# A change to a kernel

A Trainium2 kernel in Tile. Each change is traced through the code before it is run; then its result is given, and at the end why.

## The inputs

From the reference program:

~~~python
D_MODEL = 1024
BATCH = 1
SEQ = 256
DEPTH = 2
N_MIXERS = 2
N_MAMBA = (DEPTH + 1) // 2
N_MOBA = DEPTH // 2
SSM_EXPAND = 2
SSM_D_INNER = SSM_EXPAND * D_MODEL
SSM_HEAD_DIM = 64
SSM_HEADS = SSM_D_INNER // SSM_HEAD_DIM
SSM_GROUPS = 8
SSM_HEADS_PER_GROUP = SSM_HEADS // SSM_GROUPS
SSM_STATE = 128
SSM_CONV = 4
SSM_CHUNK = 256
SSM_CONV_DIM = SSM_D_INNER + 2 * SSM_GROUPS * SSM_STATE
SSM_IN_DIM = SSM_D_INNER + SSM_CONV_DIM + SSM_HEADS
ATTN_HEAD_DIM = 64
ATTN_HEADS = D_MODEL // ATTN_HEAD_DIM
MOBA_BLOCK = 256
MOBA_TOPK = 3
MOBA_Q_CHUNK = 16
ALIBI_MAX_BIAS = 8.0
D_FF = 2816
RMS_EPS = 1e-6
kernel_name = "hybrid_mamba2_moba_macaron_adaln"
_drawn_inputs = setup_inputs
def setup_inputs(seed: int = 0) -> dict:
    key = jax.random.key(seed)
    ks = jax.random.split(key, 24)
    f32 = jnp.float32
    def nrm(k, shape, s):
        return jax.random.normal(k, shape, f32) * s
    x = nrm(ks[0], (BATCH, SEQ, D_MODEL), 1.0)
    c = nrm(ks[1], (BATCH, D_MODEL), 1.0)
    norm_g = 1.0 + nrm(ks[2], (DEPTH, 3, D_MODEL), 0.05)
    mod_w = nrm(ks[3], (DEPTH, 3, D_MODEL, 3 * D_MODEL), 0.5 * D_MODEL ** -0.5)
    mod_b = nrm(ks[4], (DEPTH, 3, 3 * D_MODEL), 0.02)
    ffn_w_gate = nrm(ks[5], (DEPTH, 2, D_MODEL, D_FF), D_MODEL ** -0.5)
    ffn_w_up = nrm(ks[6], (DEPTH, 2, D_MODEL, D_FF), D_MODEL ** -0.5)
    ffn_w_down = nrm(ks[7], (DEPTH, 2, D_FF, D_MODEL), D_FF ** -0.5)
    ssm_w_in = nrm(ks[8], (N_MAMBA, D_MODEL, SSM_IN_DIM), D_MODEL ** -0.5)
    ssm_conv_w = nrm(ks[9], (N_MAMBA, SSM_CONV, 1, SSM_CONV_DIM), SSM_CONV ** -0.5)
    ssm_conv_b = nrm(ks[10], (N_MAMBA, SSM_CONV_DIM), 0.02)
    dt0 = jnp.exp(jax.random.uniform(ks[11], (N_MAMBA, SSM_HEADS), f32,
                                     math.log(1e-3), math.log(1e-1)))
    ssm_dt_bias = dt0 + jnp.log(-jnp.expm1(-dt0))
    ssm_a_log = jnp.log(jax.random.uniform(ks[12], (N_MAMBA, SSM_HEADS), f32, 1.0, 16.0))
    ssm_d = 1.0 + nrm(ks[13], (N_MAMBA, SSM_HEADS), 0.05)
    ssm_norm_w = 1.0 + nrm(ks[14], (N_MAMBA, SSM_D_INNER), 0.05)
    ssm_w_out = nrm(ks[15], (N_MAMBA, SSM_D_INNER, D_MODEL), SSM_D_INNER ** -0.5)
    attn_w_qkv = nrm(ks[16], (N_MOBA, D_MODEL, 3 * D_MODEL), D_MODEL ** -0.5)
    attn_w_out = nrm(ks[17], (N_MOBA, D_MODEL, D_MODEL), D_MODEL ** -0.5)
    final_norm_g = 1.0 + nrm(ks[18], (D_MODEL,), 0.05)
    return {"x": x, "c": c, "norm_g": norm_g, "mod_w": mod_w, "mod_b": mod_b,
            "ffn_w_gate": ffn_w_gate, "ffn_w_up": ffn_w_up, "ffn_w_down": ffn_w_down,
            "ssm_w_in": ssm_w_in, "ssm_conv_w": ssm_conv_w, "ssm_conv_b": ssm_conv_b,
            "ssm_dt_bias": ssm_dt_bias, "ssm_a_log": ssm_a_log, "ssm_d": ssm_d,
            "ssm_norm_w": ssm_norm_w, "ssm_w_out": ssm_w_out,
            "attn_w_qkv": attn_w_qkv, "attn_w_out": attn_w_out,
            "final_norm_g": final_norm_g}
def setup_inputs(seed=0):
    import zlib
    import numpy as np
    out = dict(_drawn_inputs(seed))
    spreads = {}
    factors = {'ssm_conv_b': 7.684, 'ssm_d': 6.236, 'ssm_norm_w': 3.751}
    for name, (base, spread) in spreads.items():
        noise = np.random.default_rng([zlib.crc32(name.encode()), seed]).standard_normal(out[name].shape)
        drawn = base * np.exp(spread * noise) if base else spread * noise
        out[name] = __import__('jax').numpy.asarray(drawn.astype(out[name].dtype))
    for name, factor in factors.items():
        out[name] = (out[name] * factor).astype(out[name].dtype)
    return out
~~~

## The kernel

This version passes the check below. Parts that the changes do not touch are left out, as marked.

~~~python
from contextlib import ExitStack
import concourse.bass as bass
import concourse.tile as tile
from concourse import mybir
from concourse._compat import with_exitstack
F32 = mybir.dt.float32
F32R = mybir.dt.float32r
BF = mybir.dt.bfloat16
AF = mybir.ActivationFunctionType
OP = mybir.AluOpType
D = 1024
L = 256
NK = D // 128
D_FF = 2816
NM = D_FF // 128
D_IN = 2048
HEADS_M = 32
HEADS_A = 16
EPS = 1e-6
BIG = 1e30
UW = 2048
LAG_A, LAG_B = 3, 6
LATE = {0: 2, 1: 2, 2: 1}
SUB = 8
N_RAW, N_SUB, N_MOD = 3, 6, 5
SUM_AT, ROWS_AT = 12, 20
ON_DVE = 2
PRIO = 400
AHEAD = 5
POOL_PART = (8, 11, 8, 8, 8, 8)
def ffn_units(start_up):
    units = []
    m0 = 0
    if start_up:
        m0 = 8
        for k in range(NK):
            units.append([(s, k, m) for m in range(m0) for s in ("g", "u")])
    for m in range(m0, NM):
        units.append([(s, k, m) for k in range(NK) for s in ("g", "u")])
    if not start_up:
        units[:2] = head_units(*units[:2])
    down = [("d", k, m) for m in range(NK) for k in range(NM)]
    units += [down[i:i + 16] for i in range(0, len(down), 16)]
    return units
HEAD = [(n, k, s) for n in range(2) for k in range(NK - 1) for s in range(2)]
HEAD += [(n, NK - 1, s) for n in range(2) for s in range(2)]
def head_units(a, b):
    both = [(a, b)[n][2 * k + s] for n, k, s in HEAD]
    return [both[:16], both[16:]]
def pair_unit(name, a, b):
    return [(name, k, m) for k in range(NK) for m in (a, b)]
Z0, X0, B0, C0, DT0 = 0, 16, 32, 40, 48
def mamba_units():
    units, tags = [], []
    def add(tag, blocks):
        tags.append(tag)
        units.append(blocks)
    add(("z", 0), pair_unit("i", Z0, Z0 + 1))
    add(("z", 1), pair_unit("i", Z0 + 2, Z0 + 3))
    add(("dt", 0), [("i", k, DT0) for k in range(NK)])
    for g in range(8):
        add(("bc", g), pair_unit("i", B0 + g, C0 + g))
        add(("x", g), pair_unit("i", X0 + 2 * g, X0 + 2 * g + 1))
        if g >= 2:
            add(("z", g), pair_unit("i", Z0 + 2 * g, Z0 + 2 * g + 1))
    out = [("o", k, m) for k in range(8) for m in range(NK)]
    out += [("o", k, m) for m in range(NK) for k in range(8, 16)]
    for i in range(8):
        add(("o", i), out[16 * i:16 * i + 16])
    units[:2] = head_units(*units[:2])
    return units, tags
def attn_units():
    units, tags = [], []
    def add(tag, blocks):
        tags.append(tag)
        units.append(blocks)
    add(("qk", 0), pair_unit("q", 0, 8))
    add(("qk", 1), pair_unit("q", 1, 9))
    for h in range(2):
        for kh in range(2):
# ... lines 81 to 88 left out
    units[:2] = head_units(*units[:2])
    return units, tags
M_UNITS, M_TAGS = mamba_units()
A_UNITS, A_TAGS = attn_units()
PHASES = [ffn_units(True), M_UNITS, ffn_units(False), ffn_units(False), A_UNITS, ffn_units(False)]
BASE = [sum(len(p) for p in PHASES[:i]) for i in range(len(PHASES))]
ALL_UNITS = [u for p in PHASES for u in p]
WIDTH = [128 * len(u) for u in ALL_UNITS]
OFFSET = [128 * sum(WIDTH[:i]) for i in range(len(WIDTH))]
SUBS = [(i, h) for i, u in enumerate(ALL_UNITS) for h in range(len(u) // SUB)]
SUB0 = [SUBS.index((i, 0)) for i in range(len(ALL_UNITS))]
PHASE_OF = [p for p in range(len(PHASES)) for _ in PHASES[p]]
WINDOWS = ((11, 31, 32), (BASE[1] + 4, BASE[1] + 28, 16), (BASE[2] + 6, BASE[2] + 27, 40),
           (BASE[3] + 6, BASE[3] + 27, 36), (BASE[4] + 5, BASE[4] + 9, 4))
def stream_order():
    items = []
    for j in range(6):
        for d in range(NK):
            items.append((j, 16 + d))
            if j < 5:
                items.append((j + 1, 8 + d))
        if j < 5:
            items += [(j + 1, d) for d in range(NK)]
    at = []
    for first, last, count in WINDOWS:
        at += [first + (last - first) * n / count for n in range(count)]
    assert len(at) == len(items) == 128
    order = []
    n = 0
    for i in range(len(ALL_UNITS)):
        if i < NK:
            order += [("m", 0, 8 + i)] * (i < 2) + [("m", 0, i)] + [("m", 0, 9 + i)] * (1 <= i < NK - 1)
        order.append(("w", i))
        while n < len(items) and at[n] <= i + 1:
            order.append(("m",) + items[n])
            n += 1
    assert n == len(items)
    return order
ORDER = stream_order()
LOADS = [it for i in range(NK) for it in (("m", 0, 8 + i), ("m", 0, i), ("w", i))]
LOADS += ORDER[3 * NK:3 * NK + 2] + [("c",)] + ORDER[3 * NK + 2:]
SLOT = {it: n % N_MOD for n, it in enumerate(it for it in LOADS if it[0] == "m")}
V_C, V_MB, V_NG = 0, 8, 32
V_CW, V_CB, V_SN, V_FG, V_DS, V_DT, V_AL = 200, 328, 360, 376, 384, 400, 401
V_COLS = 433
# ... lines 134 to 136 left out
def hybrid_trunk(ctx, tc, w, mod, xt, vec, const, out, dbg=None):
    nc = tc.nc
    pool = ctx.enter_context(tc.tile_pool(name="main", bufs=1))
    psp = ctx.enter_context(tc.tile_pool(name="psum", bufs=1, space=bass.MemoryType.PSUM))
    mm, act, dve, gps = nc.tensor, nc.scalar, nc.vector, nc.gpsimd
    raw = [pool.tile([128, UW], F32, name=f"raw{i}") for i in range(N_RAW)]
    hi = [pool.tile([128, 128 * SUB], F32R, name=f"hi{i}") for i in range(N_SUB)]
    lo = [pool.tile([128, 128 * SUB], F32R, name=f"lo{i}") for i in range(N_SUB)]
    mraw = [pool.tile([128, D], F32, name=f"mraw{i}") for i in range(N_MOD)]
    junk = pool.tile([128, D], BF, name="junk")
    x = pool.tile([128, NK, L], F32, name="x")
    X = pool.tile([128, NK, 2, L + 2], F32R, name="X")
    XH, XL = X[:, :, 0, :], X[:, :, 1, :]
    cb = pool.tile([128, D], F32, name="cb")
    V = pool.tile([128, V_COLS], F32, name="V")
    ident = pool.tile([128, 128], F32, name="ident")
    ones = pool.tile([128, 2], F32, name="ones")
    mask = pool.tile([128, 384], F32, name="mask")
    dist = pool.tile([128, 384], F32, name="dist")
    osel = pool.tile([128, 32], F32, name="osel")
    sel = pool.tile([128, 32], F32R, name="sel")
    b1 = pool.tile([128, 48], F32, name="b1")
    MV = pool.tile([128, 6, 3, NK], F32, name="MV")
    acc = pool.tile([128, 6, 24], F32, name="acc")
    ssq = pool.tile([128, L], F32, name="ssq")
    ssq2 = pool.tile([128, L], F32, name="ssq2")
    sqt = [pool.tile([128, L], F32, name=f"sq{i}") for i in range(2)]
    ut = [pool.tile([128, L], F32, name=f"ut{i}") for i in range(3)]
    rb = pool.tile([128, L], F32, name="rb")
    sm = pool.tile([128, 16], F32, name="sm")
    eps = pool.tile([128, 1], F32, name="eps")
    SC = pool.tile([128, 4], F32, name="SC")
    banks = [psp.tile([128, 512], F32, name=f"bank{i}") for i in range(8)]
    st = Core()
    st.bank = 0
    st.ut = 0
    st.sq = 0
    st.held = set()
    def bank(hold=False):
        while True:
            n = st.bank % 8
            st.bank += 1
            if n not in st.held:
                break
        if hold:
            st.held.add(n)
        return banks[n]
    def utmp():
        st.ut += 1
        return ut[(st.ut - 1) % 3]
    def sqtmp():
        st.sq += 1
        return sqt[(st.sq - 1) % 2]
    def tap(name, ap):
        if dbg is not None:
            dbg(nc, name, ap)
    st.d = st.p = st.m = st.mdma = st.w = st.wdma = st.s = 0
    st.cur = -1
    st.on_mod = None
    st.sub = None
    st.known = set()
    st.hook = st.pending = None
    st.u = {}
    st.ahead = 2
    def issue(last=len(LOADS)):
        while st.d < last:
            it = LOADS[st.d]
            if it[0] == "c":
                constants()
            elif it[0] == "w":
                i = it[1]
                if st.wdma - st.w >= N_RAW:
                    return
                wd = WIDTH[i]
                cut = 2 if i < NK else 1
                for h in range(cut):
                    n = wd // cut
                    nc.sync.dma_start(raw[i % N_RAW][:, n * h:n * h + n],
                                      bass.AP(tensor=w.tensor, offset=OFFSET[i] + n * h, ap=[[wd, 128], [1, n]]))
                st.wdma += 1
            else:
                if st.mdma - st.m >= N_MOD - 1:
                    return
                n = it[1] * 24 + it[2]
                nc.sync.dma_start(mraw[SLOT[it]],
# ... lines 222 to 224 left out
    def constants():
        nc.sync.dma_start(V[:, V_MB + 32:], vec[:, V_MB + 32:])
        nc.sync.dma_start(mask, const[:, 128:512])
        nc.sync.dma_start(osel, const[:, 512:544])
        nc.sync.dma_start(dist, const[:, 544:928])
        dve.tensor_scalar(b1[:, 8:].rearrange("p (a b) -> p a b", a=5),
                          V[:, V_MB + 32:V_CW].rearrange("p (a b) -> p a b", a=5)[:, :, 8:16], 1.0, None, op0=OP.add)
    def split(q):
        i, half = SUBS[q]
        wd = 128 * SUB
        r, h, l = raw[i % N_RAW][:, half * wd:half * wd + wd], hi[q % N_SUB], lo[q % N_SUB]
        act.activation(h, r, AF.Copy)
        if st.pending:
            st.pending()
            st.pending = None
        c = wd * POOL_PART[PHASE_OF[i]] // 16
        gps.tensor_sub(l[:, :c], r[:, :c], h[:, :c].bitcast(F32))
        ins = dve.tensor_sub(l[:, c:wd], r[:, c:wd], h[:, c:wd].bitcast(F32)).ins
        if i >= NK:
            st.sub = ins
    def modulation(j, c):
        a = acc[:, j, c:c + 1]
        ins = dve.scalar_tensor_tensor(junk, mraw[SLOT["m", j, c]], 1.0, cb, op0=OP.mult, op1=OP.mult, accum_out=a).ins
        if st.sub:
            tc.add_manual_dep(ins, st.sub.name, mybir.DependencyInfo(
                mybir.DependencyClass.NoSync, mybir.DependencyReason.DATA), reason="not before the splits that it follows")
        k = c % 8
        o = MV[:, j, c // 8, k:k + 1]
        b = V[:, V_MB + 32 * j + c:V_MB + 32 * j + c + 1]
        if c < 8:
            dve.tensor_scalar(o, a, b, None, op0=OP.add)
        elif c < 16:
            dve.tensor_scalar(o, a, b1[:, 8 * j + k:8 * j + k + 1],
                              V[:, V_NG + 32 * j + k:V_NG + 32 * j + k + 1], op0=OP.add, op1=OP.mult)
        else:
            dve.tensor_scalar(o, a, b, 1.0 if j % 3 == 1 else 0.5, op0=OP.add, op1=OP.mult)
        st.m += 1
        st.known.add((j, c))
        if st.on_mod:
            st.on_mod(j, c)
    def pump(q):
        q = min(q, len(SUBS) - 1)
        issue()
        while st.s <= q:
            it = ORDER[st.p]
            if it[0] == "m":
                modulation(it[1], it[2])
                st.p += 1
            else:
                split(st.s)
                last = SUBS[st.s][1] == len(ALL_UNITS[it[1]]) // SUB - 1
                st.s += 1
                if last:
# ... lines 278 to 280 left out
    def weights(i, b, n=1):
        q = SUB0[i] + b // SUB
        if q != st.cur:
            st.cur = q
            if st.hook and st.hook[0] == i and b == SUB:
                st.hook[1]()
            st.ahead = min(AHEAD, st.ahead + 1) if i >= NK else st.ahead
            pump(q + st.ahead)
        c = 128 * (b % SUB)
        return hi[q % N_SUB][:, c:c + 128 * n], lo[q % N_SUB][:, c:c + 128 * n]
    def prod(ps, i, b, xh, xl, start, stop):
        h, l = weights(i, b)
        mm.matmul(ps, h, xh, start=start, stop=False, skip_group_check=True)
        mm.matmul(ps, h, xl, start=False, stop=False, skip_group_check=True)
        mm.matmul(ps, l, xh, start=False, stop=stop, skip_group_check=True)
    def prod2(ps, i, b, x2, start, stop):
        h, l = weights(i, b)
        mm.matmul(ps, h, x2, start=start, stop=False, skip_group_check=True)
        mm.matmul(ps[:, :L], l, x2[:, 0, :], start=False, stop=stop, skip_group_check=True)
    def rstd_sum(parts, n):
        ps = bank()
        for e, s in enumerate(parts):
            for t in range(2):
                mm.matmul(ps[:, t:t + 1], s[:, 128 * t:128 * t + 128], ones[:, 0:1], start=e == 0 and t == 0,
                          stop=e == len(parts) - 1, skip_group_check=True)
        v, q, r, t = (sm[:, 2 * i:2 * i + 2] for i in range(4))
        act.activation(q, ps[:, 0:2], AF.Sqrt, scale=1.0 / n, bias=eps)
        dve.tensor_scalar(v, ps[:, 0:2], 1.0 / n, EPS, op0=OP.mult, op1=OP.add)
        dve.reciprocal(r, q)
        dve.scalar_tensor_tensor(t, r, -0.5, r, op0=OP.mult, op1=OP.mult)
        dve.tensor_mul(t, t, v)
        dve.scalar_tensor_tensor(r, t, 1.5, r, op0=OP.add, op1=OP.mult)
        return r
    def rstd_rows(r, first=False):
        ps = bank()
        for t in range(2):
            mm.transpose(ps[:, 128 * t:128 * t + 128], r[:, t:t + 1].to_broadcast([128, 128]), ident)
        if first:
            act.activation(rb, ps[:, :L], AF.Copy)
            return
        dve.tensor_copy(rb, ps[:, :L])
    def add_sq(src, first, last, total, rest):
        s = total if first else rest if last else sqtmp()
        act.activation(s, src, AF.Square)
        if not first and not last:
            gps.tensor_add(total, total, s)
    def make_x(j):
        S = MV[:, j, 0, :]
# ... lines 329 to 340 left out
    def pre_x(j, k):
        assert (j, 8 + k) in st.known
        A = MV[:, j, 1, k:k + 1]
        act.activation(XH[:, k, :L], x[:, k, :], AF.Copy, scale=A)
        dve.scalar_tensor_tensor(XL[:, k, :L], x[:, k, :], A, XH[:, k, :L].bitcast(F32),
                                 op0=OP.mult, op1=OP.subtract)
    def pre_shift(j):
        assert all((j, k) in st.known for k in range(NK))
        S = MV[:, j, 0, :]
        sb = S[:, :, None].to_broadcast([128, NK, 2])
        act.activation(XH[:, :, L:L + 2], sb, AF.Copy)
        dve.tensor_sub(XL[:, :, L:L + 2], sb, XH[:, :, L:L + 2].bitcast(F32))
    def update(j, d, ps, row=None, more=None):
        with tc.high_priority(offset=PRIO):
            assert (j, 16 + d) in st.known
            g = MV[:, j, 2, d:d + 1]
            if row is not None:
                t = utmp()
                dve.tensor_mul(t, ps, row)
                ps = t
            dve.scalar_tensor_tensor(x[:, d, :], ps, g, x[:, d, :], op0=OP.mult, op1=OP.add)
            if more is not None:
                dve.scalar_tensor_tensor(x[:, d, :], more, g, x[:, d, :], op0=OP.mult, op1=OP.add)
            add_sq(x[:, d, :], d == 0, d == NK - 1, ssq, ssq2)
            if j < 5:
                pre_x(j + 1, d)
            else:
                act.activation(x[:, d, :], x[:, d, :], AF.Copy, scale=V[:, V_FG + d:V_FG + d + 1])
    def head(j, i, evac, table):
        pss = [(bank(), bank()) for n in range(2)]
        done = 0
        steps = None
        for b, (n, k, s) in enumerate(HEAD):
            if b == SUM_AT:
                r = rstd_sum((ssq, ssq2), D)
            if b == ROWS_AT:
                rstd_rows(r)
                preload(table)
                steps = make_x(j)
            prod(pss[n][s][:, :L + 2], i + b // 16, b % 16, XH[:, k, :], XL[:, k, :], k == 0, k == NK - 1)
            if n == 1 and s == 1 and steps and k < NK - 1:
                while done <= k:
                    next(steps)
                    done += 1
        for _ in steps:
            pass
        for n in range(2):
            evac(n, *pss[n])
    def shift_cols(pa, pb, n):
        c = SC[:, 2 * n:2 * n + 2]
        dve.tensor_copy(c[:, 0:1], pa[:, L:L + 1])
        dve.tensor_copy(c[:, 1:2], pb[:, L:L + 1])
        return c
    def preload(f, pin=True):
        ins = act.activation(sm[:, 14:15], sm[:, 15:16], f)
        if pin:
            tc.keep_in_program_order(ins)
    def ffn(j, p):
        i0 = BASE[p]
        with tc.tile_pool(name=f"ffn{p}", bufs=1) as fp:
            H = fp.tile([128, NM, 2, L], F32R, name="H")
            HH, HL = H[:, :, 0, :], H[:, :, 1, :]
            sg = [fp.tile([128, L], F32, name=f"sg{n}") for n in range(2)]
            hh = [fp.tile([128, L], F32, name=f"hh{n}") for n in range(2)]
            ga = [fp.tile([128, L], F32, name=f"ga{n}") for n in range(2)]
            gb = [fp.tile([128, L], F32, name=f"gb{n}") for n in range(2)]
            n0 = [0]
            def finish(m, s, up, add):
                h = hh[m % 2]
                if add is None:
                    dve.tensor_mul(h, s, up)
                else:
                    dve.scalar_tensor_tensor(h, up, add, s, op0=OP.add, op1=OP.mult)
                act.activation(HH[:, m, :], h, AF.Copy)
                gps.tensor_sub(HL[:, m, :], h, HH[:, m, :].bitcast(F32))
            def evac(m, ps):
                s = sg[m % 2]
                act.activation(s, ps[:, :L], AF.Silu)
                finish(m, s, ps[:, L:], None)
            def evac2(m, pa, pb):
                s, a, b = sg[m % 2], ga[m % 2], gb[m % 2]
                act.activation(a, pa[:, L:], AF.Copy)
                act.activation(b, pb[:, L:], AF.Copy)
                dve.tensor_add(a, a, pa[:, :L])
                dve.tensor_add(b, b, pb[:, :L])
                act.activation(s, a, AF.Silu)
                finish(m, s, b, None)
            def evac_head(m, pa, pb):
                c = shift_cols(pa, pb, m)
                s, a, b = sg[m % 2], utmp(), utmp()
                dve.tensor_mul(a, pa[:, :L], rb)
                act.activation(s, a, AF.Silu, bias=c[:, 0:1])
                dve.tensor_mul(b, pb[:, :L], rb)
                finish(m, s, b, c[:, 1:2])
# ... lines 435 to 471 left out
    def mamba(j, p):
        i0 = BASE[p]
        with tc.tile_pool(name="mamba", bufs=1) as fp:
            GH = fp.tile([128, 16, L], F32R, name="GH")
            GL = fp.tile([128, 16, L], F32R, name="GL")
            sz = [fp.tile([128, 2, L], F32, name=f"sz{n}") for n in range(3)]
            xs = [fp.tile([128, 2, L], F32, name=f"xs{n}") for n in range(2)]
            bc = [fp.tile([128, 2, L], F32, name=f"bc{n}") for n in range(2)]
            cv = fp.tile([128, 2, L], F32, name="cv")
            th = fp.tile([128, 2, L], F32, name="th")
            cbm = fp.tile([128, 384], F32, name="cbm")
            wt = fp.tile([128, 4, 384], F32, name="wt")
            xd = [fp.tile([128, 2, 2, 128], F32, name=f"xd{n}") for n in range(2)]
            yt = fp.tile([128, 2, L], F32, name="yt")
            ssy = fp.tile([128, L], F32, name="ssy")
            ssy2 = fp.tile([128, L], F32, name="ssy2")
            ac = fp.tile([128, L], F32R, name="ac")
            dtT = fp.tile([128, L], F32, name="dtT")
            dq = fp.tile([128, 2, 32], F32, name="dq")
            nac = fp.tile([128, 2, 32], F32, name="nac")
            pac = fp.tile([128, 2, 32], F32, name="pac")
            dw = [fp.tile([128, 2, 32], F32, name=f"dw{n}") for n in range(4)]
            na = fp.tile([128, 32], F32, name="na")
            ac2 = fp.tile([128, 2, 64], F32, name="ac2")
            ahi = fp.tile([128, 2, 32], F32R, name="ahi")
            dsq = fp.tile([128, 16], F32, name="dsq")
            def silu2(dst, v, t):
                dve.scalar_tensor_tensor(dst, t, 1.0, v, op0=OP.add, op1=OP.mult)
            def evac_z(g, zs, h):
                act.activation(th, zs, AF.Tanh, scale=0.5)
                dst = sz[g % 3]
                soon(h + 1, silu2, dst, zs, th)
            def head_z(n, pa, pb):
                c = shift_cols(pa, pb, n)
                for s, ps in enumerate((pa, pb)):
                    t = utmp()
                    dve.tensor_mul(t, ps[:, :L], rb)
                    act.activation(sz[n][:, s, :], t, AF.Identity, bias=c[:, s:s + 1])
                act.activation(th, sz[n], AF.Tanh, scale=0.5)
                silu2(sz[n], sz[n], th)
            def conv(chs, ps, dst, h):
                o = cv
                for c, ch in enumerate(chs):
                    wc = V_CW + 4 * ch
                    act.activation(o[:, c, :], ps[:, c, :], AF.Identity, scale=V[:, wc + 3:wc + 4],
                                   bias=V[:, V_CB + ch:V_CB + ch + 1])
                for c, ch in enumerate(chs):
                    wc = V_CW + 4 * ch
                    for s in (1, 2, 3):
                        dve.scalar_tensor_tensor(o[:, c, s:], ps[:, c, :L - s], V[:, wc + 3 - s:wc + 4 - s],
                                                 o[:, c, s:], op0=OP.mult, op1=OP.add)
                def rest():
                    act.activation(th, o, AF.Tanh, scale=0.5)
                    silu2(dst, o, th)
                soon(h + 1, rest)
            def dt_first(ps):
                act.activation(dtT, ps, AF.Identity, bias=V[:, V_DT:V_DT + 1])
                tap("dtT", dtT)
            def dt_second():
                tc.keep_in_program_order(act.activation(na, V[:, V_AL:V_AL + 32], AF.Exp))
                act.activation(sel, osel, AF.Copy)
                gps.memset(ac.bitcast(F32), 0.0)
                dve.tensor_scalar(dsq, V[:, V_DS:V_DS + 16], 0.25, None, op0=OP.mult)
                ps = bank()
                pv = ps[:, :256].rearrange("p (t f) -> p t f", t=2)
                for t in range(2):
                    mm.transpose(pv[:, t, :], dtT[:, 128 * t:128 * t + 128], ident)
                v, e, s, q = dw
                dve.tensor_copy(v, pv[:, :, :32])
                act.activation(e, v, AF.Abs)
                act.activation(e, e, AF.Exp, scale=-1.0)
                dve.tensor_scalar(s, e, 2.0, None, op0=OP.add)
                dve.reciprocal(s, s)
# ... lines 545 to 550 left out
                dve.scalar_tensor_tensor(v, v, 0.0, e, op0=OP.max, op1=OP.add)
                act.activation(dq, v, AF.Copy, scale=0.25)
                for t in range(2):
                    dve.scalar_tensor_tensor(s[:, t, :], v[:, t, :], -4.0, na, op0=OP.mult, op1=OP.mult)
                tap("dt", v)
                tap("da", s)
            def dt_third():
                s = dw[2]
                ps = bank()
                pv = ps[:, :64].rearrange("p (t f) -> p t f", t=2)
                mm.matmul(pv[:, 0, :], mask[:, :128], s[:, 0, :], start=True, stop=True)
                mm.matmul(pv[:, 1, :], mask[:, :128], s[:, 1, :], start=True, stop=False)
                mm.matmul(pv[:, 1, :], mask[:, 128:256], s[:, 0, :], start=False, stop=True)
                dve.tensor_scalar(nac, pv, -1.0, None, op0=OP.mult)
                dve.tensor_copy(pac, pv)
                act.activation(ahi, pv, AF.Copy)
                dve.tensor_copy(ac2[:, :, :32], ahi.bitcast(F32))
                dve.tensor_sub(ac2[:, :, 32:], pv, ahi.bitcast(F32))
            def dt_fourth():
                ps = bank()
                for t in range(2):
                    mm.transpose(ps[:64, 128 * t:128 * t + 128], ac2[:, t, :], ident)
                act.activation(ac[:64, :], ps[:64, :L], AF.Copy)
                tap("ac", ac)
            def ssd_a(g, h0):
                b, c = bc[g % 2][:, 0, :], bc[g % 2][:, 1, :]
                ps = bank()
                mm.matmul(ps[:, :256], b[:, :128], c, start=True, stop=True)
                mm.matmul(ps[:, 256:384], b[:, 128:], c[:, 128:], start=True, stop=True)
                pa = (bank(), bank())
                for r in range(4):
                    h = 4 * g + r
                    mm.matmul(pa[r // 2][:, L * (r % 2):L * (r % 2) + L],
                              sel[:, h:h + 1].to_broadcast([128, 128]), ac, start=True, stop=True)
                pt = bank()
                for c in range(2):
                    for t in range(2):
                        mm.transpose(pt[:, 256 * c + 128 * t:256 * c + 128 * t + 128],
                                     xs[g % 2][:, c, 128 * t:128 * t + 128], ident)
                dve.tensor_mul(cbm, ps[:, :384], mask)
                for q in range(2):
                    for r in (2 * q, 2 * q + 1):
                        h = 4 * g + r
                        a = pa[q][:, L * (r % 2):L * (r % 2) + L]
                        for t, o, e in ((0, wt[:, r, :256], a), (1, wt[:, r, 256:], a[:, 128:])):
                            if r < ON_DVE:
                                dve.tensor_scalar(o, e, nac[:, t, h:h + 1], 0.0, op0=OP.add, op1=OP.min)
                            else:
                                act.activation(o, e, AF.Relu, bias=pac[:, t, h:h + 1], scale=-1.0)
                act.activation(wt[:, ON_DVE:, :], wt[:, ON_DVE:, :], AF.Exp, scale=-1.0)
                if ON_DVE:
                    act.activation(wt[:, :ON_DVE, :], wt[:, :ON_DVE, :], AF.Exp)
                for c in range(2):
                    for t in range(2):
                        h = 4 * g + 2 * c
                        dve.tensor_mul(xd[g % 2][:, c, t, :].rearrange("p (h f) -> p h f", h=2),
                                       pt[:, 256 * c + 128 * t:256 * c + 128 * t + 128]
                                       .rearrange("p (h f) -> p h f", h=2),
                                       dq[:, t, h:h + 2, None].to_broadcast([128, 2, 64]))
                def weigh():
                    for r in range(4):
                        (dve, gps)[r % 2].tensor_mul(wt[:, r, :], wt[:, r, :], cbm)
                at(h0 + 1, weigh)
            def ssd_b(g, h0):
                ps = bank()
                for c in range(2):
                    o = ps[:, L * c:L * c + L]
                    for t in range(2):
                        for h in range(2):
                            q = o[64 * h:64 * h + 64]
                            mm.matmul(q if t == 0 else q[:, 128:], xd[g % 2][:, c, t, 64 * h:64 * h + 64],
                                      wt[:, 2 * c + h, 256 * t:256 * t + (256 if t == 0 else 128)],
                                      start=t == 0, stop=t == 1, skip_group_check=True)
                gg = sz[g % 3]
                for c in range(2):
                    n = 2 * g + c
                    dve.scalar_tensor_tensor(yt[:, c, :], xs[g % 2][:, c, :], dsq[:, n:n + 1],
                                             ps[:, L * c:L * c + L], op0=OP.mult, op1=OP.add)
                    gps.tensor_mul(gg[:, c, :], gg[:, c, :], yt[:, c, :])
                def parts():
                    for c in range(2):
                        n = 2 * g + c
                        act.activation(GH[:, n, :], gg[:, c, :], AF.Copy, scale=V[:, V_SN + n:V_SN + n + 1])
                    for c in range(2):
                        n = 2 * g + c
                        add_sq(gg[:, c, :], n == 0, n == 15, ssy, ssy2)
                    for c in range(2):
                        n = 2 * g + c
                        dve.scalar_tensor_tensor(GL[:, n, :], gg[:, c, :], V[:, V_SN + n:V_SN + n + 1],
                                                 GH[:, n, :].bitcast(F32), op0=OP.mult, op1=OP.subtract)
                at(h0 + 1, parts)
                tap(f"y{g}", yt)
                tap(f"g{g}", gg)
            when = {}
            def at(h, f, *args):
                when.setdefault(h, []).append((f, args))
            def soon(h, f, *args):
                when.setdefault(h, []).insert(0, (f, args))
            def hook(h):
                for f, args in when.pop(h, []):
                    f(*args)
            head(j, i0, head_z, AF.Exp)
            n_o0 = M_TAGS.index(("o", 0))
            for n, (kind, g) in enumerate(M_TAGS):
                h = 2 * n + 1 + LATE.get(g, 0)
                if kind == "x":
                    at(h + LAG_B, ssd_b, g, h + LAG_B)
                elif kind == "dt":
                    at(2 * n + 2, dt_second)
                    at(2 * n + 7, dt_third)
                    at(2 * n + 9, dt_fourth)
            for n, (kind, g) in enumerate(M_TAGS):
                h = 2 * n + 1 + LATE.get(g, 0)
                if kind == "x":
                    at(h + LAG_A, ssd_a, g, h + LAG_A)
            rows = {}
            at(2 * n_o0 + 6, lambda: rows.setdefault("r", rstd_sum((ssy, ssy2), D_IN)))
            at(2 * n_o0 + 7, lambda: rstd_rows(rows["r"]))
            acc_b = []
            for n, (kind, g) in enumerate(M_TAGS):
                if n < 2:
                    continue
                i = i0 + n
                if kind != "dt":
                    st.hook = (i, lambda h=2 * n: hook(h))
                if kind == "dt":
                    ps = bank()
                    for k in range(NK):
                        prod(ps[:, :L], i, k, XH[:, k, :L], XL[:, k, :L], k == 0, k == NK - 1)
                    dt_first(ps[:, :L])
                elif kind == "o":
                    if g == 0:
                        acc_b = [bank(True) for _ in range(4)]
                    if g == 4:
                        preload(AF.Sqrt)
                        pre_shift(j + 1)
                    for b in range(16):
                        _, k, m = ALL_UNITS[i][b]
                        o = acc_b[m % 4][:, L * (m // 4):L * (m // 4) + L]
                        prod(o, i, b, GH[:, k, :], GL[:, k, :], k == 0 and m < 4, k == 15)
                        if k == 15:
                            update(j, m, o, rb)
                else:
                    ps = bank()
                    for k in range(NK):
                        for s in range(2):
                            prod(ps[:, L * s:L * s + L], i, 2 * k + s, XH[:, k, :L], XL[:, k, :L],
                                 k == 0 and s == 0, k == NK - 1)
                    hook(2 * n + 1)
                    pv = ps.rearrange("p (c t) -> p c t", c=2)
                    if kind == "z":
                        evac_z(g, pv, 2 * n + 1)
                    elif kind == "bc":
                        conv((16 + g, 24 + g), pv, bc[g % 2], 2 * n + 1)
                    else:
                        conv((2 * g, 2 * g + 1), pv, xs[g % 2], 2 * n + 1)
                hook(2 * n + 1)
            assert not when, when
            st.held.clear()
        tap("x1", x)
    def attention(j, p):
        i0 = BASE[p]
        with tc.tile_pool(name="attn", bufs=1) as fp:
            OH = fp.tile([128, NK, L], F32R, name="OH")
            OL = fp.tile([128, NK, L], F32R, name="OL")
            VT = fp.tile([128, 2, D], F32, name="VT")
            qz = [[fp.tile([128, L], F32, name=f"qz{n}{h}") for h in range(2)] for n in range(2)]
            kt = [fp.tile([128, L], F32, name=f"kt{n}") for n in range(2)]
            bh = [fp.tile([128, 384], F32, name=f"bh{n}") for n in range(2)]
            pt_ = [fp.tile([128, 384], F32, name=f"p{n}") for n in range(4)]
            pT = [fp.tile([128, 384], F32, name=f"pT{n}") for n in range(4)]
            am = [fp.tile([128, 8], F32, name=f"am{n}") for n in range(4)]
            qv = fp.tile([128, 2, L], F32, name="qv")
            for n in range(2):
                gps.memset(qz[n][0][64:], 0.0)
                gps.memset(qz[n][1][:64], 0.0)
            def evac_qk(c, q, k):
                n = c % 2
                act.activation(qz[n][0][:64], q[:64], AF.Copy, scale=0.125)
                act.activation(qz[n][1][64:], q[64:], AF.Copy, scale=0.125)
                if k is not None:
                    act.activation(kt[n], k, AF.Copy)
            def head_qk(n, pa, pb):
                c = shift_cols(pa, pb, n)
                for s, ps in enumerate((pa, pb)):
                    t = utmp()
                    dve.tensor_mul(t, ps[:, :L], rb)
                    act.activation(qv[:, 0, :] if s == 0 else kt[n], t, AF.Identity, bias=c[:, s:s + 1])
                evac_qk(n, qv[:, 0, :], None)
            sp = {}
            TILES = (slice(0, 128), slice(128, 384))
            def att_a(c):
                n = c % 2
                pss = []
                for s in range(2):
                    h = 2 * c + s
                    gps.tensor_scalar(bh[s], dist, -(2.0 ** (-8.0 * (h + 1) / HEADS_A)), None, op0=OP.mult)
                    ps = bank()
                    pss.append(ps)
                    mm.matmul(ps[:, :128], qz[n][s][:, :128], kt[n][:, :128], start=True, stop=True)
                    mm.matmul(ps[:, 128:384], qz[n][s][:, 128:], kt[n], start=True, stop=True)
                for s in range(2):
                    z = (2 * c + s) % 4
                    P, a = pt_[z], am[z]
                    for t, sl in enumerate(TILES):
                        dve.tensor_tensor_reduce(P[:, sl], pss[s][:, sl], bh[s][:, sl], op0=OP.add, op1=OP.max,
                                                 scale=1.0, scalar=-3e38, accum_out=a[:, t:t + 1])
                    dve.tensor_scalar(a[:, 2:4], a[:, 0:2], -1.0, None, op0=OP.mult)
                    for t, sl in enumerate(TILES):
                        act.activation(P[:, sl], P[:, sl], AF.Exp, bias=a[:, 2 + t:3 + t],
                                       accum_out=a[:, 4 + t:5 + t])
            def att_n(c):
                for s in range(2):
                    z = (2 * c + s) % 4
                    P, a = pt_[z], am[z]
                    dve.reciprocal(a[:, 6:8], a[:, 4:6])
                    for t, sl in enumerate(TILES):
                        dve.tensor_scalar(P[:, sl], P[:, sl], a[:, 6 + t:7 + t], None, op0=OP.mult)
            def att_b(c):
                for s in range(2):
                    z = (2 * c + s) % 4
                    P = pt_[z]
                    ps = bank()
                    mm.transpose(ps[:, :128], P[:, :128], ident)
                    mm.transpose(ps[:, 128:256], P[:, 128:256], ident)
                    mm.transpose(ps[:, 256:384], P[:, 256:384], ident)
                    if s == 0:
                        act.activation(pT[z], ps[:, :384], AF.Copy)
                    else:
                        dve.tensor_copy(pT[z], ps[:, :384])
            def att_c(c):
                ps = bank()
                for t in range(2):
                    for s in range(2):
                        z = (2 * c + s) % 4
                        f = 128 * c + 64 * s
                        o = ps[64 * s:64 * s + 64]
                        mm.matmul(o[:, :256] if t == 0 else o[:, 128:256], VT[:, t, f:f + 64],
                                  pT[z][:, :256] if t == 0 else pT[z][:, 256:],
                                  start=t == 0, stop=t == 1, skip_group_check=True)
                act.activation(OH[:, c, :], ps[:, :L], AF.Copy)
                dve.tensor_sub(OL[:, c, :], ps[:, :L], OH[:, c, :].bitcast(F32))
            head(j, i0, head_qk, AF.Exp)
            tap("kt0", kt[0])
            when = {}
            def at(h, f, *args):
                when.setdefault(h, []).append((f, args))
            def hook(h):
                for f, args in when.pop(h, []):
                    f(*args)
# ... lines 801 to 856 left out
    with tc.tile_pool(name="start", bufs=1) as sp:
        sq0 = sp.tile([128, NK, L], F32, name="sq0")
        ca = sp.tile([128, 8], F32, name="ca")
# ... lines 860 to 889 left out
    st.p = 2
    def first_x(j, c):
        k = c % 8
        if c >= 8:
            st.u[k] = utmp()
            dve.scalar_tensor_tensor(st.u[k], x[:, k, :], MV[:, j, 1, k:k + 1], rb, op0=OP.mult, op1=OP.mult)
        else:
            S, u = MV[:, j, 0, k:k + 1], st.u[k]
            act.activation(XH[:, k, :L], u, AF.Identity, bias=S)
            st.pending = lambda: dve.scalar_tensor_tensor(
                XL[:, k, :L], u, S, XH[:, k, :L].bitcast(F32), op0=OP.add, op1=OP.subtract)
    first_x(0, 8)
    first_x(0, 0)
    st.on_mod = first_x
# ... lines 904 to 916 left out
def blocks(a):
    import numpy as np
    k, n = a.shape
    return a.reshape(k // 128, 128, n // 128, 128).transpose(0, 2, 1, 3)
def columns(a):
    import numpy as np
    return np.ascontiguousarray(np.asarray(a).reshape(-1, 128).T)
# ... lines 924 to 968 left out
def build(arrays, dbg=None):
    import concourse.bacc as _bacc
    nc = _bacc.Bacc("TRN2", target_bir_lowering=False, num_devices=1)
    aps = [nc.dram_tensor(f"in_{n}_dram", a.shape, mybir.dt.from_np(a.dtype), kind="ExternalInput").ap()
           for n, a in arrays.items()]
    o = nc.dram_tensor("out_0_dram", (128, NK, L), F32, kind="ExternalOutput").ap()
    with tile.TileContext(nc) as tc:
        hybrid_trunk(tc, *aps, o, dbg=dbg)
    return nc
def kernel(**inputs):
    import numpy as np
    from concourse.bass_utils import run_bass_kernel_spmd as _run
    arrays = host_arrays(inputs)
    nc = build(arrays)
    r = _run(nc, [{f"in_{n}_dram": a for n, a in arrays.items()}], core_ids=[0])
    got = r.results[0]["out_0_dram"]
    return np.ascontiguousarray(got.transpose(1, 0, 2).reshape(1, D, L).transpose(0, 2, 1))
~~~

## The check

Each version is built for the chip and then run in the instruction-level simulator with its race detector on. The run must end, and the outputs must be finite and agree with the reference within bounds. A version can fail by a data race, a semaphore race, a deadlock, NaN or inf, wrong values, a read of memory that it has not written, or a refusal by the build. The simulator fills memory that was never written with NaN and refuses most reads of bytes that still belong to an earlier tile. Tile gives a tile its slot at its first write; tiles of one tag take their slots in the order in which the code first writes them, while other ready work may be reordered; a deadlock over slots is found when the kernel is built.

## Change 1, to the kernel above

~~~diff
--- before.py
+++ after.py
@@ -24,10 +24,9 @@
 SUB = 8
 N_RAW, N_SUB, N_MOD = 3, 6, 5
 SUM_AT, ROWS_AT = 12, 20
-ON_DVE = 2
 PRIO = 400
 AHEAD = 5
-POOL_PART = (8, 11, 8, 8, 8, 8)
+POOL_PART = (8, 0, 8, 8, 8, 8)
 def ffn_units(start_up):
     units = []
     m0 = 0
@@ -50,6 +49,8 @@
 def pair_unit(name, a, b):
     return [(name, k, m) for k in range(NK) for m in (a, b)]
 Z0, X0, B0, C0, DT0 = 0, 16, 32, 40, 48
+def half_out(g):
+    return [("o", k, m) for k in (2 * g, 2 * g + 1) for m in range(4)]
 def mamba_units():
     units, tags = [], []
     def add(tag, blocks):
@@ -62,10 +63,15 @@
         add(("bc", g), pair_unit("i", B0 + g, C0 + g))
         add(("x", g), pair_unit("i", X0 + 2 * g, X0 + 2 * g + 1))
         if g >= 2:
+            add(("p", g - 2), half_out(g - 2))
             add(("z", g), pair_unit("i", Z0 + 2 * g, Z0 + 2 * g + 1))
-    out = [("o", k, m) for k in range(8) for m in range(NK)]
-    out += [("o", k, m) for m in range(NK) for k in range(8, 16)]
-    for i in range(8):
+    out = half_out(6)
+    out += [("o", k, m) for m, n in ((4, 14), (5, 14), (6, 12)) for k in range(n)]
+    rest = [("o", k, 7) for k in range(16)]
+    for m in range(6):
+        out += [("o", 14, m), ("o", 15, m)] + rest[2 * m:2 * m + 2]
+    out += [("o", k, 6) for k in range(12, 16)] + rest[12:]
+    for i in range(5):
         add(("o", i), out[16 * i:16 * i + 16])
     units[:2] = head_units(*units[:2])
     return units, tags
@@ -98,7 +104,7 @@
 SUBS = [(i, h) for i, u in enumerate(ALL_UNITS) for h in range(len(u) // SUB)]
 SUB0 = [SUBS.index((i, 0)) for i in range(len(ALL_UNITS))]
 PHASE_OF = [p for p in range(len(PHASES)) for _ in PHASES[p]]
-WINDOWS = ((11, 31, 32), (BASE[1] + 4, BASE[1] + 28, 16), (BASE[2] + 6, BASE[2] + 27, 40),
+WINDOWS = ((11, 31, 32), (BASE[1] + 4, BASE[1] + 27, 8), (BASE[1] + 28, BASE[1] + 33, 8), (BASE[2] + 6, BASE[2] + 27, 40),
            (BASE[3] + 6, BASE[3] + 27, 36), (BASE[4] + 5, BASE[4] + 9, 4))
 def stream_order():
     items = []
@@ -238,7 +244,8 @@
             st.pending()
             st.pending = None
         c = wd * POOL_PART[PHASE_OF[i]] // 16
-        gps.tensor_sub(l[:, :c], r[:, :c], h[:, :c].bitcast(F32))
+        if c:
+            gps.tensor_sub(l[:, :c], r[:, :c], h[:, :c].bitcast(F32))
         ins = dve.tensor_sub(l[:, c:wd], r[:, c:wd], h[:, c:wd].bitcast(F32)).ins
         if i >= NK:
             st.sub = ins
@@ -588,28 +595,22 @@
                         mm.transpose(pt[:, 256 * c + 128 * t:256 * c + 128 * t + 128],
                                      xs[g % 2][:, c, 128 * t:128 * t + 128], ident)
                 dve.tensor_mul(cbm, ps[:, :384], mask)
-                for q in range(2):
-                    for r in (2 * q, 2 * q + 1):
-                        h = 4 * g + r
-                        a = pa[q][:, L * (r % 2):L * (r % 2) + L]
-                        for t, o, e in ((0, wt[:, r, :256], a), (1, wt[:, r, 256:], a[:, 128:])):
-                            if r < ON_DVE:
-                                dve.tensor_scalar(o, e, nac[:, t, h:h + 1], 0.0, op0=OP.add, op1=OP.min)
-                            else:
-                                act.activation(o, e, AF.Relu, bias=pac[:, t, h:h + 1], scale=-1.0)
-                act.activation(wt[:, ON_DVE:, :], wt[:, ON_DVE:, :], AF.Exp, scale=-1.0)
-                if ON_DVE:
-                    act.activation(wt[:, :ON_DVE, :], wt[:, :ON_DVE, :], AF.Exp)
+                for r in range(4):
+                    h = 4 * g + r
+                    a = pa[r // 2][:, L * (r % 2):L * (r % 2) + L]
+                    for t, o, e in ((0, wt[:, r, :256], a), (1, wt[:, r, 256:], a[:, 128:])):
+                        act.activation(o, e, AF.Relu, bias=pac[:, t, h:h + 1], scale=-1.0)
+                    if r % 2:
+                        act.activation(wt[:, r - 1:r + 1, :], wt[:, r - 1:r + 1, :], AF.Exp, scale=-1.0)
                 for c in range(2):
-                    for t in range(2):
-                        h = 4 * g + 2 * c
-                        dve.tensor_mul(xd[g % 2][:, c, t, :].rearrange("p (h f) -> p h f", h=2),
-                                       pt[:, 256 * c + 128 * t:256 * c + 128 * t + 128]
-                                       .rearrange("p (h f) -> p h f", h=2),
-                                       dq[:, t, h:h + 2, None].to_broadcast([128, 2, 64]))
+                    h = 4 * g + 2 * c
+                    dve.tensor_mul(xd[g % 2][:, c, :, :].rearrange("p t (h f) -> p t h f", h=2),
+                                   pt[:, 256 * c:256 * c + 256].rearrange("p (t h f) -> p t h f", t=2, h=2),
+                                   dq[:, :, h:h + 2, None].to_broadcast([128, 2, 2, 64]))
                 def weigh():
-                    for r in range(4):
-                        (dve, gps)[r % 2].tensor_mul(wt[:, r, :], wt[:, r, :], cbm)
+                    for q, e in ((1, gps), (0, dve)):
+                        o = wt[:, 2 * q:2 * q + 2, :]
+                        e.tensor_mul(o, o, cbm[:, None, :].to_broadcast([128, 2, 384]))
                 at(h0 + 1, weigh)
             def ssd_b(g, h0):
                 ps = bank()
@@ -650,44 +651,41 @@
                 for f, args in when.pop(h, []):
                     f(*args)
             head(j, i0, head_z, AF.Exp)
-            n_o0 = M_TAGS.index(("o", 0))
-            for n, (kind, g) in enumerate(M_TAGS):
-                h = 2 * n + 1 + LATE.get(g, 0)
-                if kind == "x":
-                    at(h + LAG_B, ssd_b, g, h + LAG_B)
-                elif kind == "dt":
-                    at(2 * n + 2, dt_second)
-                    at(2 * n + 7, dt_third)
-                    at(2 * n + 9, dt_fourth)
-            for n, (kind, g) in enumerate(M_TAGS):
-                h = 2 * n + 1 + LATE.get(g, 0)
-                if kind == "x":
-                    at(h + LAG_A, ssd_a, g, h + LAG_A)
+            end = [sum(len(u) // SUB for u in M_UNITS[:n + 1]) - 1 for n in range(len(M_UNITS))]
+            e = end[M_TAGS.index(("dt", 0))]
+            at(e + 1, dt_second)
+            at(e + 6, dt_third)
+            at(e + 8, dt_fourth)
+            xe = {g: end[n] + LATE.get(g, 0) for n, (kind, g) in enumerate(M_TAGS) if kind == "x"}
+            for g in range(8):
+                at(xe[g] + LAG_B, ssd_b, g, xe[g] + LAG_B)
+            for g in range(8):
+                at(xe[g] + LAG_A, ssd_a, g, xe[g] + LAG_A)
             rows = {}
-            at(2 * n_o0 + 6, lambda: rows.setdefault("r", rstd_sum((ssy, ssy2), D_IN)))
-            at(2 * n_o0 + 7, lambda: rstd_rows(rows["r"]))
+            at(xe[7] + 8, lambda: rows.setdefault("r", rstd_sum((ssy, ssy2), D_IN)))
+            at(xe[7] + 9, lambda: rstd_rows(rows["r"]))
             acc_b = []
             for n, (kind, g) in enumerate(M_TAGS):
                 if n < 2:
                     continue
                 i = i0 + n
-                if kind != "dt":
-                    st.hook = (i, lambda h=2 * n: hook(h))
+                if len(M_UNITS[n]) == 2 * SUB:
+                    st.hook = (i, lambda h=end[n] - 1: hook(h))
                 if kind == "dt":
                     ps = bank()
                     for k in range(NK):
                         prod(ps[:, :L], i, k, XH[:, k, :L], XL[:, k, :L], k == 0, k == NK - 1)
                     dt_first(ps[:, :L])
-                elif kind == "o":
+                elif kind in "po":
                     if g == 0:
-                        acc_b = [bank(True) for _ in range(4)]
-                    if g == 4:
+                        acc_b += [bank(True) for _ in range(2)]
+                    if kind == "o" and g == 2:
                         preload(AF.Sqrt)
+                    if kind == "o" and g == 4:
                         pre_shift(j + 1)
-                    for b in range(16):
-                        _, k, m = ALL_UNITS[i][b]
-                        o = acc_b[m % 4][:, L * (m // 4):L * (m // 4) + L]
-                        prod(o, i, b, GH[:, k, :], GL[:, k, :], k == 0 and m < 4, k == 15)
+                    for b, (_, k, m) in enumerate(M_UNITS[n]):
+                        o = acc_b[2 * (m // 4) + m % 2][:, L * (m % 4 // 2):L * (m % 4 // 2) + L]
+                        prod(o, i, b, GH[:, k, :], GL[:, k, :], k == 0 and m % 4 < 2, k == 15)
                         if k == 15:
                             update(j, m, o, rb)
                 else:
@@ -696,15 +694,15 @@
                         for s in range(2):
                             prod(ps[:, L * s:L * s + L], i, 2 * k + s, XH[:, k, :L], XL[:, k, :L],
                                  k == 0 and s == 0, k == NK - 1)
-                    hook(2 * n + 1)
+                    hook(end[n])
                     pv = ps.rearrange("p (c t) -> p c t", c=2)
                     if kind == "z":
-                        evac_z(g, pv, 2 * n + 1)
+                        evac_z(g, pv, end[n])
                     elif kind == "bc":
-                        conv((16 + g, 24 + g), pv, bc[g % 2], 2 * n + 1)
+                        conv((16 + g, 24 + g), pv, bc[g % 2], end[n])
                     else:
-                        conv((2 * g, 2 * g + 1), pv, xs[g % 2], 2 * n + 1)
-                hook(2 * n + 1)
+                        conv((2 * g, 2 * g + 1), pv, xs[g % 2], end[n])
+                hook(end[n])
             assert not when, when
             st.held.clear()
         tap("x1", x)
~~~

### Trace

1. The diff hunk by hunk.
- Constants: `ON_DVE` goes; `POOL_PART[1]` becomes 0.
- `half_out` and `mamba_units`: one-sub units `("p", 0..5)` of 8 blocks appear; the `("o", i)` units shrink to 5.
- `WINDOWS`: the Mamba window is cut into 8 + 8.
- `split`: the Pool subtraction gets the guard `if c:`.
- `ssd_a`: all four exponent rows go through ACT; the `xd` product becomes one 4-D op per `c`; `weigh` takes row pairs on Pool and DVE with a broadcast `cbm`.
- Hook numbering: `end[n]` counts subs instead of `2 * n + 1`; `xe` holds the hook number of each x unit.
- Output accumulation: `acc_b` grows by 2 banks at `("p", 0)` and 2 at `("o", 0)`; the bank index is `2 * (m // 4) + m % 2`.

2. Does the block list still cover the product? The p units give 6 × 8 = 48. `out` is 8 + 14 + 14 + 12 = 48, plus 6 × 4 = 24, plus 4 + 4 = 8, so 80 = 5 × 16. The total is 128 = 16 × 8. For m 0..3, k 0..11 come from p, 12 and 13 from `half_out(6)`, 14 and 15 from the loop. m 4 and 5 have 14 + 2, m 6 has 12 + 4, m 7 has `rest` 12 + 4. Each pair appears once. How `host_arrays` lays out the units is left out.

3. `WINDOWS` sums to 32 + 8 + 8 + 40 + 36 + 4 = 128, as the assert asks. Modulation items 32..39 are (1,20..23) and (2,12..15); items 40..47 are (2,0..7), the last at BASE[1] + 28 + 4.375, so after unit 32. `pre_shift(2)` comes at `("o", 4)`, unit 35. `update(1, m)` starts at unit 34. Both asserts hold.

4. Accumulation flags. m=0 and m=1 start banks 0 and 1, and m=2 and m=3 take columns 256.. of the same banks without a start. In `half_out(0)` the order for k=0 is m = 0, 1, 2, 3, so the clear precedes both. m=4 and m=5 start banks 2 and 3 before m=6 and m=7 write their other halves. The Trainium skill's PSUM page says that `first_mm` clears the bits of the whole bank and that a later write finding them clear overwrites. No second start falls in an open group.

5. The numbering by hand. Unit lengths in subs are 2, 2, 1, then 2 for each full unit. So `end` is 1, 3, 4 (dt), 6 (bc0), 8 (x0), 10 (bc1), 12 (x1), 14 (bc2), 16 (x2), 17 (p0), 19 (z2), 21 (bc3), 23 (x3), 24 (p1), 26 (z3). The last x unit ends at 51, z7 at 54, and o0..o4 at 56, 58, 60, 62, 64. Every h from 4 on is called: `end - 1` through `st.hook` for 16-block units, `end` after each unit. dt_second is at 5, dt_third at 10, dt_fourth at 12, and ssd_a(0) at 13, so nothing is scheduled into a missed h.

6. Buffers reused across groups. `xe` is 10, 14, 17, 23, 30, 37, 44, 51. ssd_a falls at 13, 17, 20, 26, 33, 40, 47, 54 and ssd_b at 16, 20, 23, 29, 36, 43, 50, 57. At h = 20 ssd_b(1) was registered before ssd_a(2), so the single `wt` is read before it is overwritten. `xs[0]` is rewritten by the x2 `rest` at 17, after ssd_b(0) at 16. `bc[0]` is rewritten at 15, after ssd_a(0) at 13. `sz[2]` is filled at 20 and read at 23. These close.

7. Do the held banks break the rotation? With 2 held, 6 remain. In bc3 the unit's bank plus ssd_b(1) (1) and ssd_a(2) (4) make exactly 6 distinct banks. At z7 the unit's bank plus 4 leave one; `("o", 0)` takes that one and then z7's own bank, which `silu2` still reads at hook 55. The new banks are first written at b = 8, and `weights` calls the hook at `b == SUB` before that matmul, with `silu2` at its front through `insert(0, ...)`. It closes narrowly.

8. Who writes `GH[:, k, :]` before each p unit reads it? The writer is `parts`, queued by `at(h0 + 1, parts)`. For p1, parts(1) runs at 21 and the unit begins after hook 23. For p2, parts(2) runs at 24 and the unit begins after hook 30. For o0, parts(6) runs at 51, before the unit. For k = 14 and 15, parts(7) runs at 58 and the first read is in o3. For p0 the sum is `xe[0] + LAG_B` = 8 + 2 + 6 = 16, so parts(0) is queued at 17.

9. When is 17 called relative to p0's matmuls? p0 is unit 9 with `end[9]` = 17. It has 8 blocks, so `if len(M_UNITS[n]) == 2 * SUB` sets no mid-unit hook, and b never reaches `SUB`. The kind "p" branch calls `prod(o, i, b, GH[:, k, :], GL[:, k, :], ...)` eight times for k = 0, 1, and only then comes the loop's closing `hook(end[n])`, which is hook 17. Hook 16 runs ssd_b(0) at the end of x2, but this only appends parts(0) to 17; the second call of hook 16 finds nothing there.

10. Could some other line write `GH` earlier? `GH` and `GL` are new tiles of the "mamba" pool, and the only printed writers are the activation and the `scalar_tensor_tensor` in `parts`. Tile derives dependencies from the order in which the code writes the instructions, so the matmuls cannot be made to depend on a later write; the later write would wait for them instead. The eight products read `GH[:, 0:2, :]` and `GL[:, 0:2, :]` with nothing in them, on every schedule.

11. Remaining places, briefly. `update(..., rb)` begins in o3, after rstd_rows at hook 60. The `xd` operands have three free dimensions of equal shape [2, 2, 64]; `weigh` on Pool touches only SBUF (`wt`, `cbm`). `nac` is still written though its printed reader is gone, which is harmless. With c = 0 the DVE subtraction covers the whole width.

12. Weighing: the numbering, banks and flags hold, and the narrow case at z7 closes. The p0 unit reads the first two slices of `GH` and `GL` one hook before their only writer. This is certain and early in the Mamba phase, so a read of unwritten memory is expected to be reported first; a NaN in the output would only be its sequel.

Verdict before the run: it reads memory that it has not written, or goes out of bounds (chance of passing: 4 in 100).

### Result

The version read memory that it had not written, or went out of bounds.

~~~text
RuntimeError: Attempt to read data for sbuf tensor GH_1990 (id: 62) accessed memory that's potentially conflicting with
  - H_192 (line 408, id: 53)
~~~

## Trying a fix

Step 9 found it: `GH_1990` is the `GH` that p0 reads before hook 17, and `H_192` is an earlier feed-forward `H` whose bytes it still holds. The repair must put `parts(0)` before p0; adding z2 first lets z2's mid-unit hook 17 do that.

~~~diff
--- before.py
+++ after.py
@@ -64,6 +64,6 @@
         add(("x", g), pair_unit("i", X0 + 2 * g, X0 + 2 * g + 1))
         if g >= 2:
+            add(("z", g), pair_unit("i", Z0 + 2 * g, Z0 + 2 * g + 1))
             add(("p", g - 2), half_out(g - 2))
-            add(("z", g), pair_unit("i", Z0 + 2 * g, Z0 + 2 * g + 1))
     out = half_out(6)
     out += [("o", k, m) for m, n in ((4, 14), (5, 14), (6, 12)) for k in range(n)]
~~~

z2 now covers hooks 17 and 18 and p0 ends at 19, so both slices are written first. The x units keep their numbers. z2's bank, `ssd_a(1)`'s four and the two held ones are distinct; `silu2` at 19 still finds its bank and `th`. At z7 `silu2` runs at 54, before `("o", 0)` takes banks. The left-out host layout likely follows the unit lists; that and a hidden second fault are the remaining risks. Chance of passing: 83 in 100.

The patched version passed the check.

The pass confirms that with z2 ahead of p0 the program runs and agrees with the reference; the patched version was not run on a chip. The swap cures the fault and keeps every part of the change, but each p unit now waits behind its z unit. Calling `hook(end[n])` ahead of the p products is another place, not tried. That the host layout follows the unit lists was a guess; the pass agrees with it.

## Why change 1 failed

The deciding rule comes from step 10 and the code: a tile must be written earlier in program order than it is read, since dependencies follow that order. On a chip the same program would also multiply leftover bytes into output blocks 0 to 3 (not run). In the old kernel these two slices were safe because all its `("o", i)` units stood after the last z unit.

The trace in hindsight. Steps 8 to 10 decided it. False words: step 10, "with nothing in them": the message shows bytes of `H`, an earlier tile. Step 7, "The new banks are first written at b = 8": this holds for `acc_b[2]` only; z7's bank is `acc_b[3]`, first written by m=5 at block 22 of `out`, b = 6 of o1, so the margin is wider. The pass of the patched version supports the closed doubts on flags, banks and buffer reuse in its own order of units, where z7's `silu2` comes at hook 54. The trace left the layout in `host_arrays` open as unprinted.

To carry over. When consumer units are moved earlier among producers that run from numbered hooks, compute for each slice that they read the hook that issues its write, and check that it is called before the first matmul that reads that slice; a unit too short for a mid-unit hook calls its own hook only after its products.
